# A change to a kernel

A Trainium2 kernel in raw Bass. Each change is traced through the code before it is run; then its result is given, and at the end why.

## The inputs

From the reference program:

~~~python
D_MODEL = 1024
BATCH = 1
SEQ = 512
DEPTH = 2
GRID_W = 64
CTX_LEN = 256
EPS = 1e-6
ATTN_Q_BLOCK = 128
NA_HEADS = 4
NA_HEAD_DIM = 64
NA_WIN_H = 8
NA_WIN_W = 16
NA_WIDTH = NA_HEADS * NA_HEAD_DIM
MLA_HEADS = 4
MLA_Q_RANK = 256
MLA_KV_RANK = 128
MLA_NOPE_DIM = 64
MLA_ROPE_DIM = 32
MLA_V_DIM = 64
MLA_WIDTH = MLA_HEADS * MLA_V_DIM
ROPE_THETA = 10000.0
GLA_HEADS = 4
GLA_DK = 64
GLA_DV = 128
GLA_KW = GLA_HEADS * GLA_DK
GLA_VW = GLA_HEADS * GLA_DV
GLA_GATE_RANK = 16
GLA_TAU = 16.0
GLA_CHUNK = 64
N_BRANCH = 3
N_EXPERTS = 16
EXPERT_FF = 1024
EC_CAPACITY = 2
IN_SIZES = (NA_WIDTH, NA_WIDTH, NA_WIDTH,
            MLA_Q_RANK, MLA_KV_RANK, MLA_ROPE_DIM,
            GLA_KW, GLA_KW, GLA_VW, GLA_GATE_RANK, GLA_GATE_RANK, GLA_VW,
            D_MODEL, D_MODEL, D_MODEL)
D_IN = sum(IN_SIZES)
kernel_name = 'hybrid_na_mla_gla_ec_diffusion_block'
_drawn_inputs = setup_inputs
def setup_inputs(seed: int = 0) -> dict:
    key = jax.random.key(seed)
    ks = iter(jax.random.split(key, 32))
    def nrm(shape, std):
        return jax.random.normal(next(ks), shape, jnp.float32) * std
    def gain(shape):
        return 1.0 + nrm(shape, 0.02)
    D = D_MODEL
    return {
        'x': nrm((BATCH, SEQ, D), 1.0),
        'c': nrm((BATCH, D), 1.0),
        'ctx': nrm((BATCH, CTX_LEN, D), 1.0),
        'c_ctx': nrm((D,), 1.0),
        'ada_w': nrm((DEPTH, D, 6 * D), 0.5 * D ** -0.5),
        'ada_b': nrm((DEPTH, 6 * D), 0.01),
        'norm1': gain((DEPTH, D)),
        'norm2': gain((DEPTH, D)),
        'w_in': nrm((DEPTH, D, D_IN), D ** -0.5),
        'na_rpb': nrm((DEPTH, NA_HEADS, 2 * NA_WIN_H - 1, 2 * NA_WIN_W - 1), 0.1),
        'mla_q_norm': gain((DEPTH, MLA_Q_RANK)),
        'mla_w_uq': nrm((DEPTH, MLA_Q_RANK, MLA_HEADS * (MLA_NOPE_DIM + MLA_ROPE_DIM)), MLA_Q_RANK ** -0.5),
        'mla_kv_norm': gain((DEPTH, MLA_KV_RANK)),
        'mla_w_ukv': nrm((DEPTH, MLA_KV_RANK, MLA_HEADS * (MLA_NOPE_DIM + MLA_V_DIM)), MLA_KV_RANK ** -0.5),
        'gla_w_af': nrm((DEPTH, GLA_GATE_RANK, GLA_KW), GLA_GATE_RANK ** -0.5),
        'gla_b_af': 1.0 + nrm((DEPTH, GLA_KW), 0.5),
        'gla_w_ab': nrm((DEPTH, GLA_GATE_RANK, GLA_KW), GLA_GATE_RANK ** -0.5),
        'gla_b_ab': 1.0 + nrm((DEPTH, GLA_KW), 0.5),
        'gla_o_norm': gain((DEPTH, GLA_DV)),
        'w_br_a': nrm((DEPTH, NA_WIDTH, D), NA_WIDTH ** -0.5),
        'w_br_b': nrm((DEPTH, MLA_WIDTH, D), MLA_WIDTH ** -0.5),
        'w_br_c': nrm((DEPTH, GLA_VW, D), GLA_VW ** -0.5),
        'w_out': nrm((DEPTH, D, D), D ** -0.5),
        'moe_router': nrm((DEPTH, D, N_EXPERTS), D ** -0.5),
        'moe_w_gate': nrm((DEPTH, N_EXPERTS, D, EXPERT_FF), D ** -0.5),
        'moe_w_up': nrm((DEPTH, N_EXPERTS, D, EXPERT_FF), D ** -0.5),
        'moe_w_down': nrm((DEPTH, N_EXPERTS, EXPERT_FF, D), EXPERT_FF ** -0.5),
        'final_norm': gain((D,)),
    }
def setup_inputs(seed=0):
    import zlib
    import numpy as np
    out = dict(_drawn_inputs(seed))
    spreads = {}
    factors = {'ada_b': 4.844,
     'norm1': 7.158,
     'norm2': 6.112,
     'na_rpb': 8.0,
     'mla_q_norm': 8.0,
     'mla_kv_norm': 8.0,
     'gla_o_norm': 8.0,
     'final_norm': 3.116}
    for name, (base, spread) in spreads.items():
        noise = np.random.default_rng([zlib.crc32(name.encode()), seed]).standard_normal(out[name].shape)
        drawn = base * np.exp(spread * noise) if base else spread * noise
        out[name] = __import__('jax').numpy.asarray(drawn.astype(out[name].dtype))
    for name, factor in factors.items():
        out[name] = (out[name] * factor).astype(out[name].dtype)
    return out
~~~

## The kernel

This version passes the check below. Parts that the changes do not touch are left out, as marked.

~~~python
from contextlib import ExitStack
import numpy as np
import concourse.bass as bass
from concourse import mybir
F32 = mybir.dt.float32
F32R = mybir.dt.float32r
ALU = mybir.AluOpType
ACT = mybir.ActivationFunctionType
AX_X = mybir.AxisListType.X
P = 128
D = 1024
KD = D // P
SEQ, CTX = 512, 256
TOK = SEQ + CTX
NT = TOK // P
CT = CTX // P
DEPTH = 2
# ... lines 18 to 21 left out
ROPE = 32
# ... lines 23 to 28 left out
E = 16
CAPL, CAPC = 2 * SEQ // E, 2 * CTX // E
GE = 4
# ... lines 32 to 36 left out
PAIR_SLOTS = 8
SLOTS_OF = (PAIR_SLOTS + 3, PAIR_SLOTS + 4)
# ... lines 39 to 43 left out
    return out
PAIR_STEPS = pair_steps()
PAIR_LOADS = [(j, matrix, kp) for what, j, kp in PAIR_STEPS for matrix in (("gate", "up") if what == "gu" else ("down",))]
# ... lines 47 to 52 stand in the diff
    what, j, kp = PAIR_STEPS[n]
    return (j - 1 if what == "gu" and kp == 0 and j else j + 1 if (what, j, kp) == ("down", GE - 2, 3) else None)
def used(j, matrix, half):
# ... lines 56 to 61 left out
PADW = 2 * GRID_W - 1
# ... lines 63 to 67 left out
FIRST_JOBS = 4
MIX = len(CHUNKS)
CHUNKS += tuple([(O_M + b * D + 256 * i, 256)] for i in range(KD // 2) for b in range(3))
# ... lines 71 to 76 stand in the diff
R_AB, R_N1, R_N2, R_C, R_CC, R_QN, R_KVN, R_ON, R_BF, R_BB, R_ALL = 0, 48, 56, 64, 72, 80, 82, 83, 84, 86, 88
def constants():
    k = np.zeros((P, K_ALL), np.float32)
# ... lines 80 to 90 left out
    for tile in range(SEQ // P):
        tok = tile * P + np.arange(P)
        for half, pos in enumerate((tok // GRID_W, tok % GRID_W)):
            ang = pos.astype(np.float32)[:, None] * inv
            at = tile * ROPE + half * 16
# ... lines 96 to 101 left out
def hybrid_kernel(nc, a, out):
    ctx = ExitStack()
    with ctx:
# ... lines 105 to 108 left out
        def sems(name):
            return [sem(f"{name}{l}") for l in range(DEPTH)]
        KB = 256
        with nc.sbuf_tensor("h_lo", [P, KD, TOK], F32R) as h_lo:
            pass
        x_sb = sb("x_sb", [P, NT, D])
        with (nc.sbuf_tensor("oT", [P, KD, TOK], F32) as oT, nc.sbuf_tensor("ring", [P, 2, 16 * KB], F32) as ring,
              nc.sbuf_tensor("arena", [P, 96 * KB], F32) as arena, nc.sbuf_tensor("hT", [P, KD, TOK], F32) as hT):
            pass
        with (nc.sbuf_tensor("oT_lo", [P, KD, TOK], F32R) as oT_lo, nc.sbuf_tensor("m_lo", [P, 2, MT, P], F32R) as m_lo,
              nc.sbuf_tensor("y_hi", [P, KD, TOK], F32R) as y_hi, nc.sbuf_tensor("oT_hi", [P, KD, TOK], F32R) as oT_hi,
              nc.sbuf_tensor("yT_lo", [P, KD, TOK], F32R) as yT_lo, nc.sbuf_tensor("m_hi", [P, MT, P], F32R) as m_hi,
              nc.sbuf_tensor("arena_88_96", [P, 8 * KB], F32), nc.sbuf_tensor("h_hi", [P, KD, TOK], F32R) as h_hi):
            pass
        with (nc.sbuf_tensor("oT_ring_r", [P, 56 * KB], F32R) as oT_ring_r, nc.sbuf_tensor("arena_r", [P, 96 * KB], F32R) as arena_r,
              nc.sbuf_tensor("hT_r", [P, 24 * KB], F32R) as hT_r):
# ... lines 125 to 127 left out
        cst = sb("cst", [P, K_ALL])
        vT = sb("vT", [P, R_ALL])
        silc = sb("silc", [P, 2, KD])
        group_sum = sb("group_sum", [P, 2])
        modT = [sb(f"modT{l}", [P, 48, 2]) for l in range(DEPTH)]
        ada_row = sb("ada_row", [P, 256])
        scl = sb("scl", [P, 2, KD, 2])
        router = sb("router", [P, KD + 1, E])
        st = sb("st", [P, 64])
# ... lines 137 to 142 left out
        with nc.sbuf_tensor("row_at", [P, 3 + 2 * GE], mybir.dt.uint32) as row_at:
# ... lines 144 to 146 left out
        oTf = oT[:, :, :].rearrange("p a b -> p (a b)")
# ... lines 148 to 150 left out
        def carve(flat, kb, *dims):
            n = int(np.prod(dims))
            v = flat[:, int(kb * KB):int(kb * KB) + n]
            if len(dims) == 1:
                return v
            names = "abcd"[:len(dims)]
            return v.rearrange(f"p ({' '.join(names)}) -> p {' '.join(names)}",
                               **{c: d for c, d in zip(names, dims)})
        ar = arena[:, :]
        ident = cst[:, K_ID:K_ID + P]
# ... lines 161 to 165 left out
        xn2 = carve(oTf, 0, NT, D)
        vecs = carve(hTf, 22, P)
# ... lines 168 to 216 left out
        ye_l, ye_c = carve(hTf, 6, 2, D), carve(hTf, 14, D)
        hid = carve(ringf, 0, D)
        g_act = carve(ringf, 7, 2, 512)
        sel_l, selw_l = carve(ringf, 11, 4, GE, CAPL), carve(ringf, 15, 4, GE, CAPL)
        sel_c, selw_c = carve(ringf, 19, CT, GE, CAPC), carve(ringf, 20, CT, GE, CAPC)
        selT_l, selT_c = carve(ringf, 21, 2, SEQ), carve(ringf, 25, CTX)
        gate5 = carve(ringf, 26, D)
        ring_rr = oT_ring_r[:, 24 * KB:56 * KB]
# ... lines 225 to 230 stand in the diff
        p_raw = [carve(ar, 8 * i, 2, D) for i in range(PAIR_SLOTS)]
        p_raw = [p_raw + [carve(oTf, 8 * i, 2, D) for i in range(3)],
                 p_raw + [carve(x_flat, 0, 2, D), carve(oTf, 0, 2, D), carve(ar, 74, 2, D), carve(ar, 82, 2, D)]]
        def raw_pair(l, g, i):
            return p_raw[l][(g * PER_TURN + i) % SLOTS_OF[l]]
        p_hidT, p_xg = carve(ar, 64, KD, CAPL), carve(ar, 66, KD, GE, CAPL)
        c_hidT, c_xg, c_act = carve(ar, 64, KD, ROWS), carve(ar, 67, KD, GE, ROWS), carve(ar, 79, 3, 512)
        fin_row = carve(ar, 90, D)
        fin = carve(ar, 4, SEQ // P, D)
        ps = [ctx.enter_context(nc.psum_tensor(f"ps{i}", [P, 512], F32)) for i in range(8)]
        rpb_scratch = [nc.dram_tensor(f"rpb_scratch{l}", [H * 15, PADW], F32, kind="Internal").ap()
                       for l in range(DEPTH)]
        mix_spill = [nc.dram_tensor(f"mix_spill{l}", [KD, P, 3, TOK], F32, kind="Internal").ap() for l in range(DEPTH)]
        xn2_spill = nc.dram_tensor("xn2_spill", [TOK, D], F32, kind="Internal").ap()
# ... lines 245 to 267 left out
        def ada_bank(h):
            return ps[7] if h >= ada_first("na") else ps[2 + h % 2]
        def ada_zeroed(h):
            return 1 + sum(h >= ada_first(stage) for stage in list(ADA)[1:])
        def late_sums(h):
            return ps[6 + h % 2][:, 0:256], ps[0][:, 0:4]
# ... lines 274 to 328 left out
        def mix_ended(l, stage, u):
            for place in (0, 1):
                at = mix_half(l, stage, u, place)
# ... lines 332 to 356 left out
        def beside_states(l, i, d):
            n, at, points = KD * len(projections(l)["og"]), 2 * i + d, 2 * KV_STEPS
# ... lines 359 to 382 left out
        vec_in, small_in, mla_in = sem("vec_in"), sem("small_in"), sem("mla_in")
# ... lines 384 to 386 left out
        vecs_up, vecs_ok = sem("vecs_up"), sem("vecs_ok")
        silu_ok, mod_ok, mod_late = sem("silu_ok"), sem("mod_ok"), sem("mod_late")
        nrm_ss, nrm_ms, nrm_root = sem("nrm_ss"), sem("nrm_ms"), sem("nrm_root")
        xn_ok = sem("xn_ok")
# ... lines 391 to 412 left out
        y_up, y_ok = sem("y_up"), sem("y_ok")
# ... lines 414 to 416 left out
        pair_in, p_used = [sem(f"pair_in{i}") for i in range(PAIR_SLOTS)] + first_and_pair_in, sem("p_used")
        xn2_out, slots_up, row_at_ok, xg_odd_ok, rows_in = (sem("xn2_out"), sem("slots_up"), sem("row_at_ok"), sem("xg_odd_ok"), sem("rows_in"))
        scattered, weights_ok = sem("scattered"), sem("weights_ok")
        sel_ok, selT_up, selT_ok = sem("sel_ok"), sem("selT_up"), sem("selT_ok")
        xg_up, xg_sum_ok = sem("xg_up"), sem("xg_sum_ok")
        gu_silu, hid_ok = sem("gu_silu"), sem("hid_ok")
# ... lines 423 to 426 left out
        turn_own = sem("turn_own")
# ... lines 428 to 430 left out
        NQ = [len(q_tiles(l)) for l in range(DEPTH)]
        UNITS = [H * n for n in NQ]
        NORMS = [n for l in range(DEPTH) for n in (NT, NQ[l])] + [SEQ // P]
# ... lines 434 to 447 left out
        def slot_row(g, j):
            at = 3 + GE * (g % 2) + j
            return row_at[:, at:at + 1]
        def x_back(ti):
            return pair_in[ti], 16 * slot_landings(DEPTH - 1, ti)
        def slot_landings(l, slot):
            loads = sum(len(range(slot, TURNS * PER_TURN, slots)) for slots in SLOTS_OF[:l] if slot < slots)
            return loads + max(1, LATE_SLOTS.count(slot)) + (1 if l and slot < NT else 0)
        def slot_count(l, j, slots):
# ... lines 457 to 462 stand in the diff
            eng.wait_ge(proj_dve, before("proj_dve", l) + n // 2)
        def units(l):
# ... lines 465 to 468 left out
        KV_STEPS = NCH - 1
        def before(name, l):
            if name in ATTENTION:
                return sum(ATTENTION[name](i // 2) for i in range(l))
            return sum(COUNTS[name](i) if callable(COUNTS[name]) else COUNTS[name] for i in range(l))
        ATTENTION = {n: lambda l: UNITS[l] for n in ("s_up", "s_max", "s_exp", "p_up", "p_dve", "sum_ok")}
        ATTENTION |= {"p_act": lambda l: H * (NT - CT), "p_lat": lambda l: H * (NT - CT), "o_up": lambda l: UNITS[l] // 2, "o_ok": lambda l: UNITS[l] // 2}
        TURNS = E // GE
# ... lines 477 to 535 left out
        def _(sp):
            sp.dma_start(cst[:, :], a["constants"]).then_inc(cst_in, 16)
            def chunk_load(l, m):
                if m >= 2:
                    sp.wait_ge(*chunk_used(l, m - 2))
                at = 0
# ... lines 542 to 557 left out
            def route_loads():
# ... lines 559 to 563 left out
                sp.wait_ge(y_ok, 2 * NQ[0])
# ... lines 565 to 571 left out
            def x_loaded(done):
                sp.dma_start(x_sb[:, 0:CT, :], a["ctx"][0].rearrange("(t p) d -> p t d", p=P)).then_inc(done, 16)
                sp.dma_start(x_sb[:, CT:NT, :], a["x"][0].rearrange("(t p) d -> p t d", p=P)).then_inc(done, 16)
            def chunks_and_rows(l):
# ... lines 576 to 583 left out
                else:
# ... lines 585 to 588 left out
                    for t in range(NT):
                        sp.dma_start(x_sb[:, t, :], x_acc[t * P:(t + 1) * P, :]).then_inc(x_back(t)[0], 16)
# ... lines 591 to 601 left out
            def pair_loads(l, g):
                for i, (j, matrix, kp) in enumerate(PAIR_LOADS):
                    n = g * PER_TURN + i
                    if n >= SLOTS_OF[l]:
                        sp.wait_ge(p_used, before("p_used", l) + PAIR_SLOTS + (n + 1 - SLOTS_OF[l]))
                    if l == 0 and n == PAIR_SLOTS:
                        sp.wait_ge(xn2_out, 16 * NT)
# ... lines 609 to 611 left out
                    if l == 0 and n == LOADS_AHEAD:
                        sp.wait_ge(rows_in, 48)
                    if l == 0 and n == SLOTS_OF[l]:
# ... lines 615 to 622 stand in the diff
                for b in range(3):
                    sp.dma_start(raw_weights(j)[:, w_tiles(b), :],
# ... lines 625 to 630 left out
                for done in mix_stored:
                    sp.wait_ge(done, before("mix_stored", l) + 8 * sum(job[3] <= j | 1 for job in mix_jobs(l)))
# ... lines 633 to 637 left out
            for l in range(DEPTH):
# ... lines 639 to 644 left out
                else:
                    sp.dma_start(x_sb[:, CT:NT, :], x_acc[CTX:TOK, :].rearrange("(t p) d -> p t d", p=P)).then_inc(x_in, 16)
# ... lines 647 to 650 left out
                sp.wait_ge(y_ok, before("y_ok", l) + 2 * NQ[l])
                for t in range(NT if l == 0 else 0):
                    sp.wait_ge(xn_ok, NORMS[0] + t + 1)
                    sp.dma_start(xn2_spill[t * P:(t + 1) * P, :], xn2[:, t, :]).then_inc(xn2_out, 16)
# ... lines 655 to 661 left out
        def _(pool):
            nc.gpsimd.memset(mst[:, :, :], 1.0)
            nc.gpsimd.memset(router[:, KD, :], 0.0).then_inc(p_used, PAIR_SLOTS)
            def rows_fetched(g):
                if g:
                    pool.wait_ge(xg_up, KD * g)
                for p in range(3):
                    pool.wait_ge(row_at_ok, 4 * g + p + 1)
                    nc.gpsimd.indirect_dma_start(g_rows[p], None, xn2_spill, bass.IndirectOffsetOnAxis(row_at[:, p:p + 1], 0)).then_inc(rows_in, 16)
            def rows_added(g, j):
# ... lines 672 to 674 left out
                nc.gpsimd.indirect_dma_start(x_acc, bass.IndirectOffsetOnAxis(slot_row(g, j)[0:ROWS, :], 0), ye[j][0:ROWS, :], None,
                                             compute_op=ALU.add).then_inc(scattered, 16)
            def rows_loaded(l):
                if l:
                    pool.wait_ge(lg_up, before("lg_up", l))
                rows = ((R_AB, 48, a["ada_b"][l]), (R_N1, 8, a["norm1"][l]), (R_N2, 8, a["norm2"][l]), (R_C, 8, a["c"][0]),
                        (R_CC, 8, a["c_ctx"]), (R_QN, 2, a["mla_q_norm"][l]), (R_KVN, 1, a["mla_kv_norm"][l]),
                        (R_ON, 1, a["gla_o_norm"][l]), (R_BF, 2, a["gla_b_af"][l]), (R_BB, 2, a["gla_b_ab"][l]))
                for r, n, src in rows:
                    pool.dma_start(vecs[r:r + n, :], src.rearrange("(r c) -> r c", c=P)).then_inc(vec_in, 16)
# ... lines 685 to 692 stand in the diff
                pool.wait_ge(gate_zero, before("gate_zero", l) + 1)
                for d, name in enumerate(("gla_w_af", "gla_w_ab")):
                    pool.dma_start(w_decay[RANK * d:RANK * d + RANK, d, :], a[name][l]).then_inc(small_in, 16)
# ... lines 696 to 700 left out
                for half in range(2):
                    for h in range(H):
                        src = bass.AP(rpb_scratch[l].tensor, (h * 15 + 1 - half) * PADW, [[1, 64], [PADW, 14], [1, 64]])
                        pool.dma_start(bias_raw[64 * half:64 * half + 64, h, :, :], src).then_inc(bias_in, 16)
# ... lines 705 to 713 left out
                if l == 0:
                    pool.wait_ge(xn2_out, 16 * NT)
# ... lines 716 to 718 left out
                    for g in range(TURNS):
                        rows_added(g, 0)
                        if g + 1 < TURNS:
# ... lines 722 to 728 stand in the diff
        def _(pe):
            mm, tr = nc.tensor.matmul, nc.tensor.transpose
            def modulation_products(events):
                for h, k in events:
                    alone = h >= ada_first("na")
# ... lines 734 to 740 stand in the diff
                        pe.wait_ge(ada_zero, ada_zeroed(h))
                        if h >= 2:
# ... lines 743 to 745 left out
                    elif (h % 2, k) == (0, 0):
# ... lines 747 to 753 left out
            def late_product(h):
# ... lines 755 to 757 left out
                w, to = late_home(h), late_sums(h)[0]
                for k in range(KD):
                    r = 32 * (k % ADA_COLS)
                    last = mm(to[r:r + 2, :], silc[:, :, k], w[:, k, :], start=k < ADA_COLS, stop=k >= KD - ADA_COLS)
                last.then_inc(ada_up, 1)
            def late_turned(h):
                pe.wait_ge(ada_copied, h + 1)
                pe.wait_ge(ada_raw, h)
                for c in range(2):
                    last = mm(late_sums(h)[1][:, 2 * c:2 * c + 2], ada_row[0:ADA_ROWS, tile(c)], group_sum[0:ADA_ROWS, :], start=True, stop=True)
                last.then_inc(ada_turned, 1)
            def late_products(hs):
                for i, h in enumerate(hs):
                    late_product(h)
                    if i:
                        late_turned(h - 1)
# ... lines 774 to 805 left out
            def mix_steps(l, stage, u, place):
                at = mix_half(l, stage, u, place)
# ... lines 808 to 823 left out
            def norm_and_first_jobs(l):
# ... lines 825 to 837 left out
                pe.wait_ge(xn_ok, sum(NORMS[:s + 1]))
# ... lines 839 to 852 left out
            def norm_transposes(l):
# ... lines 854 to 859 left out
                pe.wait_ge(xn_ok, sum(NORMS[:s + 1]))
# ... lines 861 to 871 left out
                for k in range(KD):
# ... lines 873 to 877 left out
                    if CTX_NORMS[s]:
                        if k >= 2:
                            pe.wait_ge(h_ctx, before("h_ctx", l) + k - 1)
                        for t in range(CT):
                            last = tr(ps[4 + k % 2][:, tile(t)], xn2[:, t, tile(k)], ident)
# ... lines 883 to 886 left out
            def modulation(l):
                pe.wait_ge(cst_in, 16)
# ... lines 889 to 895 stand in the diff
                    pe.wait_ge(ada_raw, ADA["first"])
            def gates(l):
# ... lines 898 to 910 left out
            def decay_logits(l, u):
                d, kt = u // 2, u % 2
                if u == 0:
                    jobs_done(pe, l, "ga")
                    pe.wait_ge(small_in, before("small_in", l) + 48)
# ... lines 916 to 1162 left out
            def route(l):
# ... lines 1164 to 1166 left out
                for t in q_tiles(l):
                    bank, at = (ps[2], t - CT) if t >= CT else (ps[3], t)
# ... lines 1169 to 1174 left out
                for t in q_tiles(l):
                    bank, r, at = (ps[1], 0, t - CT) if t >= CT else (ps[2], 0, t)
# ... lines 1177 to 1188 left out
                for t in q_tiles(l):
                    r, at = (0, t - CT) if t >= CT else (32, t)
# ... lines 1191 to 1196 left out
            def experts_in_groups(l):
# ... lines 1198 to 1258 left out
                def gather(g, dt):
                    if dt == 0:
                        pe.wait_ge(rows_in, 48 * g + 48)
                    if dt >= gather_banks(g):
                        pe.wait_ge(*scaled_by(g, dt - gather_banks(g)))
                    for p in range(3):
                        last = tr(ps[dt % gather_banks(g)][:, tile(p)], g_rows[p][:, tile(dt)], ident)
                    last.then_inc(xg_up, 1)
                def turn(g, first, final):
# ... lines 1268 to 1273 left out
                    for j in range(1, GE):
                        gate_up(g, j, first, final)
                        down(g, j - 1)
                        if j == 2 and not final:
                            pe.wait_ge(weights_ok, g + 2)
                            pe.wait_ge(row_at_ok, 4 * g + 8)
# ... lines 1280 to 1286 left out
                pe.wait_ge(row_at_ok, 4)
# ... lines 1288 to 1292 left out
            def experts_paired(l):
                nq = 2 * NQ[l]
                gelu_banks = [[ps[0], ps[1]], [ps[2], ps[3]]]
                def gate_up(g, n):
                    _, j, kp = PAIR_STEPS[n]
                    i = PAIR_LOADS.index((j, "gate", kp))
                    if kp == 0 and j >= 2:
                        pe.wait_ge(hid_ok, before("hid_ok", l) + g * 8 + (2 * (j - 2) + 2))
                    pair_arrived(l, g, i)
                    pair_arrived(l, g, i + 1)
                    for kk in range(2):
# ... lines 1304 to 1306 left out
                        for half in range(2):
                            bank = gelu_banks[j % 2][half]
# ... lines 1309 to 1313 left out
                def down(g, n):
# ... lines 1315 to 1321 left out
                    for kk in range(2):
# ... lines 1323 to 1325 left out
                        for half in range(2):
                            last = mm(ps[5][64 * half:64 * half + 64, :], p_hidT[:, k, :],
                                      raw_pair(l, g, i)[:, kk, 512 * half:512 * half + 512], start=k == 0, stop=k == KD - 1)
                    last.then_inc(p_used, 1)
                def hidden_there(g, j):
                    pe.wait_ge(hid_ok, before("hid_ok", l) + g * 8 + (2 * j + 2))
                    if j:
                        pe.wait_ge(hidT_act, before("hidT_act", l) + g * GE + j)
                def hidden_turned(j):
# ... lines 1335 to 1349 stand in the diff
                    if not first:
                        pe.wait_ge(x_ok, before("x_ok", l) + g * nq)
                    for p in range(2):
                        for t in range(4):
                            last = tr(ps[6 + p][:, tile(t)], selw_l[:, t, 2 * p:2 * p + 2, :].rearrange("p a b -> p (a b)"), ident)
                        last.then_inc(selT_up, 1)
                def scatter(g, q):
                    if q == 0:
                        pe.wait_ge(ye_ok, before("ye_ok", l) + g * 8 + 8)
                        pe.wait_ge(selT_ok, before("selT_ok", l) + g * 2 + 2)
# ... lines 1360 to 1365 left out
                def last_scatter(p, q):
                    m = p * nq + q
                    if q == 0:
                        pe.wait_ge(ye_ok, before("ye_ok", l) + (TURNS - 1) * 8 + 4 * p + 4)
                        pe.wait_ge(selT_ok, before("selT_ok", l) + (TURNS - 1) * 2 + 2)
                    if m >= 2:
                        pe.wait_ge(x_ok, before("x_ok", l) + (TURNS - 1) * nq + (m - 1))
                    t, cols = q_tiles(l)[q // 2], slice(512 * (q % 2), 512 * (q % 2) + 512)
                    mm(ps[6 + q % 2][:, :], selT_l[:, p, tile(t - CT)], ye_l[:, p, cols], start=True, stop=True).then_inc(sc_up, 1)
                def turn(g, first, final):
                    if not first:
                        pe.wait_ge(xg_sum_ok, before("xg_sum_ok", l) + g * KD + KD)
# ... lines 1378 to 1384 stand in the diff
                            hidden_turned(pair_turned_after(n))
                        if not first and n < nq:
                            scatter(g - 1, n)
                        if n == PAIR_SEL:
# ... lines 1389 to 1398 stand in the diff
                turn(TURNS - 1, False, True)
                for q in range(nq):
                    last_scatter(1, q)
            for l in range(DEPTH):
# ... lines 1403 to 1421 left out
        def _(act):
# ... lines 1423 to 1437 left out
            def copied(l, name, i, bank):
                _, _, width, kind, where, dst, scale = projections(l)[name][i]
                n = first_job(l, name) + i
                if n % 2 == 0:
                    act.wait_ge(proj_up, before("proj_up", l) + n + 1)
                    m, size = (dst.shape[0], where.stop - where.start) if kind == "F" else (P, width)
                    do(dst, bank[0:m, 0:size], ACT.Copy, scale=scale).then_inc(proj_act, 1)
# ... lines 1445 to 1450 left out
            def square(s, ti, junk):
                t = NT - NORMS[s] + ti
                do(junk[:, t - (CT if s == 2 * DEPTH else 0), :], x_sb[:, t, :], ACT.Square, accum_out=st[:, t:t + 1]).then_inc(nrm_ss, 1)
            def rooted(s, ti):
                t = NT - NORMS[s] + ti
                act.wait_ge(nrm_ms, sum(NORMS[:s]) + ti + 1)
# ... lines 1457 to 1509 left out
            def attention(l, i):
# ... lines 1511 to 1513 left out
                def exps(u):
# ... lines 1515 to 1521 left out
                    if t >= CT:
                        src = s_bias[:, u % 2, :] if i == 0 else ps[2 * (u % 2)][:, :]
# ... lines 1524 to 1541 left out
            def grouped(l):
# ... lines 1543 to 1564 left out
                def weights_kept(g):
# ... lines 1566 to 1568 left out
                    for j in range(GE):
                        w, at = slot_w[:, g % 2, j, :], 384 + 5 * (j // 2) + j
# ... lines 1571 to 1594 left out
            def paired(l):
# ... lines 1596 to 1606 left out
                def gathered(g, dt, ahead=False):
                    bank = ps[4 + dt % 4] if ahead else ps[dt % 4]
# ... lines 1609 to 1812 left out
        def _(dve):
# ... lines 1814 to 1826 left out
            def copied(l, name, i, bank):
                _, _, width, kind, where, dst, scale = projections(l)[name][i]
                n = first_job(l, name) + i
                if n % 2:
                    dve.wait_ge(proj_up, before("proj_up", l) + n + 1)
                    m, size = (dst.shape[0], where.stop - where.start) if kind == "F" else (P, width)
                    v.tensor_scalar(dst, bank[0:m, 0:size], scale, None, ALU.mult).then_inc(proj_dve, 1)
# ... lines 1834 to 1847 left out
            def mean(s, ti):
                t = NT - NORMS[s] + ti
                dve.wait_ge(nrm_ss, sum(NORMS[:s]) + ti + 1)
                v.tensor_scalar(st[:, 8 + t:9 + t], st[:, t:t + 1], 1.0 / D, EPS, ALU.mult, ALU.add).then_inc(nrm_ms, 1)
            def scaled(s, ti):
                t = NT - NORMS[s] + ti
                dve.wait_ge(nrm_root, sum(NORMS[:s]) + ti + 1)
# ... lines 1855 to 1860 stand in the diff
                if ti >= 1:
                    mean(s, ti - 1)
                if ti >= 2:
                    scaled(s, ti - 2)
            def normed_last(s):
                mean(s, NORMS[s] - 1)
                scaled(s, NORMS[s] - 2)
                scaled(s, NORMS[s] - 1)
            def modulation_rows(events):
                for h, k in events:
                    if k == KD - 1:
# ... lines 1872 to 1874 left out
                        v.tensor_copy(ada_row[0:ADA_ROWS, :], ada_bank(h)[0:ADA_ROWS, 0:256]).then_inc(ada_copied, 1)
# ... lines 1876 to 1892 left out
            def modulate(l):
                s = 2 * l + 1
                if CTX_NORMS[s]:
                    for k in range(KD):
                        dve.wait_ge(hc_up, KD * sum(CTX_NORMS[:s]) + k + 1)
# ... lines 1898 to 1996 left out
            def grouped(l):
# ... lines 1998 to 2022 left out
                def one_hot(g, first):
                    if not first:
                        dve.wait_ge(slots_up, 3 * g)
                    v.tensor_copy(turn_s[:, 0, :, :], slot[:, :, bass.ds(g * GE, GE)]).then_inc(turn_own, 1)
                    if first:
                        v.tensor_copy(turn_w[:, :, GE], cst[:, K_ROW:K_ROW + NT])
                    v.tensor_copy(turn_w[:, :, 0:GE], aff[:, :, bass.ds(g * GE, GE)]).then_inc(turn_own, 1)
                    dve.wait_ge(turn_own, before("turn_own", l) + g * 2 + 2)
# ... lines 2031 to 2035 left out
                def rows_found(g):
                    for p in range(3):
                        dve.wait_ge(slots_up, 3 * g + (3 if g else p + 1))
                        v.tensor_copy(row_at[:, p:p + 1], ps[slot_bank(g, p)][:, 388 + 5 * p:389 + 5 * p]).then_inc(row_at_ok, 1)
                    if g >= 2:
                        dve.wait_ge(scattered, 16 * GE * (g - 1))
                    for j in range(GE):
                        at = 388 + 5 * (j // 2)
                        v.tensor_copy(slot_row(g, j)[0:64, :], ps[slot_bank(g, j // 2)][64 * (j % 2):64 * (j % 2) + 64, at:at + 1])
                        last = v.tensor_copy(slot_row(g, j)[64:96, :], ps[slot_bank(g, 2)][32 * j:32 * j + 32, 398:399])
                    last.then_inc(row_at_ok, 1)
                def gathered(g, dt):
                    dve.wait_ge(xg_up, g * KD + (dt + 1))
# ... lines 2049 to 2073 left out
                turn(TURNS - 1, False, True)
# ... lines 2075 to 2077 left out
            def paired(l):
                q0, nq = q_tiles(l)[0], 2 * NQ[l]
                def hidden(g, j):
                    if j:
# ... lines 2082 to 2089 stand in the diff
                    for half in range(2):
                        cols = slice(512 * half, 512 * half + 512)
                        v.tensor_tensor(ye_l[r:r + 64, j // 2, cols], ps[5][64 * half:64 * half + 64, :],
                                        gate5[64 * half:64 * half + 64, cols], ALU.mult).then_inc(ye_ok, 1)
                def one_hot(g, first):
                    if not first:
                        dve.wait_ge(selT_up, before("selT_up", l) + g * 2)
                    v.tensor_copy(turn_s[:, 0, q0:NT, :], slot[:, q0:NT, bass.ds(g * GE, GE)]).then_inc(turn_own, 1)
                    v.tensor_copy(turn_s[:, 1, q0:NT, :], aff[:, q0:NT, bass.ds(g * GE, GE)]).then_inc(turn_own, 1)
                    dve.wait_ge(turn_own, before("turn_own", l) + g * 3 + 2)
                    for t in range(q0, NT):
# ... lines 2101 to 2106 stand in the diff
                        last = v.tensor_tensor(selw_l[:, t - CT, :, :], sel_l[:, t - CT, :, :],
                                               turn_s[:, 1, t, :].unsqueeze(2).to_broadcast([P, GE, CAPL]), ALU.mult)
                    last.then_inc(sel_ok, 1)
                def added(g, q):
                    t, cols = q_tiles(l)[q // 2], slice(512 * (q % 2), 512 * (q % 2) + 512)
                    dve.wait_ge(sc_up, before("sc_up", l) + g * nq + (q + 1))
                    v.tensor_tensor(x_sb[:, t, cols], x_sb[:, t, cols], ps[6 + q % 2][:, :], ALU.add).then_inc(x_ok, 1)
                def last_added(p, q):
                    t, cols = q_tiles(l)[q // 2], slice(512 * (q % 2), 512 * (q % 2) + 512)
                    dve.wait_ge(sc_up, before("sc_up", l) + (TURNS - 1 + p) * nq + (q + 1))
                    v.tensor_tensor(x_sb[:, t, cols], x_sb[:, t, cols], ps[6 + q % 2][:, :], ALU.add).then_inc(x_ok, 1)
                def turn(g, first, final):
                    for n, (what, j, kp) in enumerate(PAIR_STEPS):
# ... lines 2120 to 2125 left out
                        if final and PAIR_EARLY <= n < PAIR_EARLY + nq:
                            last_added(0, n - PAIR_EARLY)
                        if not final and n == PAIR_NEXT_SEL:
# ... lines 2129 to 2134 stand in the diff
                for g in range(1, TURNS - 1):
                    turn(g, False, False)
                turn(TURNS - 1, False, True)
                dve.wait_ge(small_in, before("small_in", DEPTH) + 16)
# ... lines 2139 to 2142 left out
                normed_last(2 * l + 2)
            cleared(ps[2], ps[3])
            dve.wait_ge(cst_in, 16)
# ... lines 2146 to 2152 stand in the diff
                        normed_behind(0, ti)
                    normed_last(0)
# ... lines 2155 to 2160 left out
                biased(l, slice(0, 16))
# ... lines 2162 to 2440 left out
~~~

## The check

Each version is built for the chip and then run in the instruction-level simulator with its race detector on. The run must end, and the outputs must be finite and agree with the reference within bounds. A version can fail by a data race, a semaphore race, a deadlock, NaN or inf, wrong values, a read of memory that it has not written, or a refusal by the build. The simulator fills memory that was never written with NaN and refuses most reads of bytes that still belong to an earlier tile.

## Change 1, to the kernel above

~~~diff
--- before.py
+++ after.py
@@ -47,6 +47,7 @@
 PER_TURN = len(PAIR_LOADS)
 PAIR_SEL, PAIR_NEXT_SEL, PAIR_GATHER = 9, 14, len(PAIR_STEPS) - D // P
 PAIR_EARLY = 20
+PAIR_ROWS = 16
 def pair_used(what, j):
     return PAIR_SLOTS + PAIR_LOADS.index((j, "up" if what == "gu" else "down", 3)) + 1
 def pair_turned_after(n):
@@ -71,6 +72,7 @@
 K_ID, K_TRI, K_IOTA, K_WIN, K_COS, K_SIN, K_ONE, K_ROW = 0, 128, 384, 448, 512, 640, 768, 896
 K_ALL = K_ROW + NT
 LG_ROWS = 32 * 3 + E
+PAIRED_AT = (128, 192)
 ADA_COLS = 4
 ADA_ROWS = 32 * (ADA_COLS - 1) + 2
 LAT, CX = slice(CTX, TOK), slice(0, CTX)
@@ -225,6 +227,7 @@
         g_sel = carve(ring_rr, 11, 4, GE, CAPL), carve(ring_rr, 19, CT, GE, CAPC)
         g_selT = carve(ring_rr, 21, 2, SEQ), carve(ring_rr, 25, CTX)
         g_hid = carve(ringf, 0, 512)
+        p_rows = [carve(oTf, 8, D), carve(oTf, 12, D)]
         g_rows = [carve(ringf, 2, D), carve(ringf, 6, D), carve(ar, 85, D)]
         ye = [carve(hTf, 4 * j, D) for j in range(GE)]
         aff, slot = carve(hTf, 21, NT, E), carve(hTf, 21.5, NT, E)
@@ -457,6 +460,12 @@
             return sum(1 for k in range(KD) if k % slots == j % slots) * l + j // slots + 1
         def tile(t):
             return slice(t * P, (t + 1) * P)
+        def turned_columns(h, c):
+            return slice(c, 2 * P, 2) if h >= 24 and 24 <= 2 * (h % 24) < 40 else tile(c)
+        def by_pairs(row, pieces):
+            return row.rearrange("q (a p b) -> q a p b", a=pieces, b=2)
+        def in_pairs(row, pieces):
+            return row.rearrange("q (a b p) -> q a p b", a=pieces, b=2)
         def jobs_done(eng, l, name):
             n = last_job(l, name)
             eng.wait_ge(proj_act, before("proj_act", l) + (n + 1) // 2)
@@ -615,8 +624,12 @@
                         for t in range(NT):
                             sp.dma_start(x_acc[t * P:(t + 1) * P, :], x_sb[:, t, :]).then_inc(x_kept, 16)
                     src = a["moe_w_" + matrix][l, bass.ds(g * GE + j, 1), kp * 256:kp * 256 + 256, :]
-                    sp.dma_start(raw_pair(l, g, i), src.rearrange("e (k p) n -> p (e k) n", p=P)
-                                 ).then_inc(pair_in[n % SLOTS_OF[l]], 16)
+                    src = src.rearrange("e (p k) n -> p (e k) n" if l else "e (k p) n -> p (e k) n", p=P)
+                    sp.dma_start(raw_pair(l, g, i), src).then_inc(pair_in[n % SLOTS_OF[l]], 16)
+                    if l and n == SLOTS_OF[l] - 1:
+                        sp.wait_ge(xn_ok, sum(NORMS[:2 * l + 2]))
+                        for t in range(CT, NT):
+                            sp.dma_start(xn2_spill[t * P:(t + 1) * P, :], xn2[:, t, :]).then_inc(xn2_out, 16)
             def merge_load(l, j):
                 if j >= W_SLOTS:
                     sp.wait_ge(m_ok, before("m_ok", l) + 3 * NSEG[l] * (j - W_SLOTS + 1))
@@ -685,8 +698,11 @@
             for l in range(DEPTH):
                 if l == 0:
                     rows_loaded(l)
-                pool.dma_start(router[:, 0:KD, :], a["moe_router"][l].rearrange("(k p) e -> p k e", p=P)
-                               ).then_inc(small_in, 16)
+                if l == 0:
+                    pool.dma_start(router[:, 0:KD, :], a["moe_router"][l].rearrange("(k p) e -> p k e", p=P)).then_inc(small_in, 16)
+                else:
+                    pool.dma_start(router[:, 0:KD, :].rearrange("p (a b) e -> p a b e", b=2),
+                                   a["moe_router"][l].rearrange("(a p b) e -> p a b e", b=2, p=P)).then_inc(small_in, 16)
                 if l:
                     pool.wait_ge(ye_ok, before("ye_ok", l))
                 nc.gpsimd.memset(w_decay[0:2 * RANK, :, :], 0.0).then_inc(gate_zero, 1)
@@ -722,7 +738,12 @@
                             rows_fetched(g + 1)
                         for j in range(1, GE):
                             rows_added(g, j)
-            pool.wait_ge(y_ok, before("y_ok", DEPTH))
+            pool.wait_ge(xn2_out, 16 * NT + 16 * (NT - CT))
+            for g in range(1, TURNS):
+                pool.wait_ge(xg_up, before("xg_up", DEPTH - 1) + KD * g)
+                pool.wait_ge(row_at_ok, 4 * TURNS + g)
+                for p in range(2):
+                    nc.gpsimd.indirect_dma_start(p_rows[p], None, xn2_spill, bass.IndirectOffsetOnAxis(row_at[:, p:p + 1], 0)).then_inc(rows_in, 16)
             fn = a["final_norm"]
             pool.dma_start(fin_row, bass.AP(fn.tensor, fn.offset, [[0, P], [1, D]])).then_inc(small_in, 16)
         @block.tensor
@@ -734,7 +755,7 @@
                     if k is None:
                         pe.wait_ge(ada_copied, h + 1)
                         for c in range(2):
-                            last = tr(ada_bank(h)[:, 256 + P * c:256 + P * c + ADA_ROWS], ada_row[0:ADA_ROWS, tile(c)], ident[0:ADA_ROWS, 0:ADA_ROWS])
+                            last = tr(ada_bank(h)[:, 256 + P * c:256 + P * c + ADA_ROWS], ada_row[0:ADA_ROWS, turned_columns(h, c)], ident[0:ADA_ROWS, 0:ADA_ROWS])
                         last.then_inc(ada_turned, 1)
                         continue
                     if k == 0:
@@ -889,7 +910,12 @@
                 pe.wait_ge(vec_in, before("vec_in", l) + 160)
                 if l:
                     pe.wait_ge(ye_ok, before("ye_ok", l))
-                tr(ps[1][:, 0:R_ALL], vecs[0:R_ALL, :], ident[0:R_ALL, 0:R_ALL]).then_inc(vecs_up, 1)
+                last = tr(ps[1][:, 0:R_ALL], vecs[0:R_ALL, :], ident[0:R_ALL, 0:R_ALL])
+                for b in range(2 * l):
+                    for half in range(2):
+                        last = mm(ps[1][64 * half:64 * half + 64, PAIRED_AT[b]:PAIRED_AT[b] + R_ALL // 2], vecs[0:R_ALL, b:P:2],
+                                  ident[0:R_ALL, half:R_ALL:2], start=True, stop=True)
+                last.then_inc(vecs_up, 1)
                 if l == 0:
                     pe.wait_ge(silu_ok, 1)
                     modulation_products(ada_events("first", 0, 1))
@@ -1335,15 +1361,30 @@
                     for k in range(KD):
                         last = tr(ps[4][:, k * CAPL:(k + 1) * CAPL], hid[0:CAPL, tile(k)], ident[0:CAPL, 0:CAPL])
                     last.then_inc(hidT_up, 1)
-                def gather(g, dt, ahead=False):
-                    bank = ps[4 + dt % 4] if ahead else ps[dt % 4]
+                def first_gather(dt):
                     if dt == 0:
-                        pe.wait_ge(turn_own, before("turn_own", l) + g * 3 + 3)
+                        pe.wait_ge(turn_own, before("turn_own", l) + 3)
+                    if dt >= 4:
+                        pe.wait_ge(xg_sum_ok, before("xg_sum_ok", l) + (dt - 3))
+                    for t in range(4):
+                        last = mm(ps[4 + dt % 4][:, 0:GE * CAPL], xn2[:, CT + t, tile(dt)],
+                                  sel_l[:, t, :, :].rearrange("p a b -> p (a b)"), start=t == 0, stop=t == 3)
+                    last.then_inc(xg_up, 1)
+                def rows_found(g):
+                    pe.wait_ge(turn_own, before("turn_own", l) + g * 3 + 3)
+                    pe.wait_ge(selT_ok, before("selT_ok", l) + g * 2)
+                    for p in range(2):
+                        for t in range(4):
+                            last = mm(ps[6][:, p:p + 1], sel_l[:, t, 2 * p:2 * p + 2, :].rearrange("p a b -> p (a b)"), cst[:, K_ROW + CT + t:K_ROW + CT + t + 1],
+                                      start=t == 0, stop=t == 3)
+                    last.then_inc(slots_up, 1)
+                def rows_turned(g, dt):
+                    if dt == 0:
+                        pe.wait_ge(rows_in, 48 * TURNS + 32 * g)
                     if dt >= 4:
                         pe.wait_ge(xg_sum_ok, before("xg_sum_ok", l) + g * KD + (dt - 3))
-                    for t in range(4):
-                        last = mm(bank[:, 0:GE * CAPL], xn2[:, CT + t, tile(dt)],
-                                  sel_l[:, t, :, :].rearrange("p a b -> p (a b)"), start=t == 0, stop=t == 3)
+                    for p in range(2):
+                        last = tr(ps[dt % 4][:, tile(p)], p_rows[p][:, tile(dt)], ident)
                     last.then_inc(xg_up, 1)
                 def selection_turned(g, first):
                     pe.wait_ge(sel_ok, before("sel_ok", l) + g + 1)
@@ -1378,7 +1419,7 @@
                     for n, (what, j, kp) in enumerate(PAIR_STEPS):
                         if first and n < 4:
                             for dt in ((0, 1, 2), (3, 4), (5, 6), (7,))[n]:
-                                gather(0, dt, ahead=True)
+                                first_gather(dt)
                             pe.wait_ge(xg_sum_ok, before("xg_sum_ok", l) + 2 * n + 2)
                         (gate_up if what == "gu" else down)(g, n)
                         if pair_turned_after(n) is not None:
@@ -1389,10 +1430,12 @@
                             selection_turned(g, first)
                         if final and PAIR_EARLY <= n < PAIR_EARLY + nq:
                             last_scatter(0, n - PAIR_EARLY)
+                        if not final and n == PAIR_ROWS:
+                            rows_found(g + 1)
                         if not final and n >= PAIR_GATHER:
                             if n == PAIR_GATHER:
                                 pe.wait_ge(hid_ok, before("hid_ok", l) + g * 8 + 8)
-                            gather(g + 1, n - PAIR_GATHER)
+                            rows_turned(g + 1, n - PAIR_GATHER)
                 turn(0, True, False)
                 for g in range(1, TURNS - 1):
                     turn(g, False, False)
@@ -1855,6 +1898,8 @@
                 link(v.reciprocal(st[:, 24 + t:25 + t], st[:, 16 + t:17 + t]))
                 if s == 2 * DEPTH:
                     v.scalar_tensor_tensor(fin[:, ti, :], x_sb[:, t, :], st[:, 24 + t:25 + t], fin_row, ALU.mult, ALU.mult).then_inc(fin_ok, 1)
+                elif s == 3:
+                    v.tensor_scalar(in_pairs(xn2[:, t, :], KD // 2), by_pairs(x_sb[:, t, :], KD // 2), st[:, 24 + t:25 + t], None, ALU.mult).then_inc(xn_ok, 1)
                 else:
                     v.tensor_scalar((xn2 if s % 2 else xn1)[:, t, :], x_sb[:, t, :], st[:, 24 + t:25 + t], None, ALU.mult).then_inc(xn_ok, 1)
             def normed_behind(s, ti):
@@ -2082,8 +2127,8 @@
                         dve.wait_ge(hidT_up, before("hidT_up", l) + g * GE + j)
                     for half in range(2):
                         dve.wait_ge(gu_silu, before("gu_silu", l) + g * 8 + (2 * j + half + 1))
-                        v.tensor_tensor(hid[0:CAPL, 512 * half:512 * half + 512], g_act[64:128, half, :],
-                                        ps[2 * (j % 2) + half][64:128, :], ALU.mult).then_inc(hid_ok, 1)
+                        v.tensor_tensor(in_pairs(hid[0:CAPL, 512 * half:512 * half + 512], 2), by_pairs(g_act[64:128, half, :], 2),
+                                        by_pairs(ps[2 * (j % 2) + half][64:128, :], 2), ALU.mult).then_inc(hid_ok, 1)
                 def results(g, j):
                     dve.wait_ge(p_used, before("p_used", l) + g * PER_TURN + pair_used("down", j))
                     r = 64 * (j % 2)
@@ -2101,6 +2146,9 @@
                         last = v.tensor_tensor(sel_l[:, t - CT, :, :], iota[:, 0:CAPL].unsqueeze(1).to_broadcast([P, GE, CAPL]),
                                                turn_s[:, 0, t, :].unsqueeze(2).to_broadcast([P, GE, CAPL]), ALU.is_equal)
                     last.then_inc(turn_own, 1)
+                def rows_kept(g):
+                    dve.wait_ge(slots_up, 4 * TURNS + g)
+                    v.tensor_copy(row_at[:, 0:2], ps[6][:, 0:2]).then_inc(row_at_ok, 1)
                 def weighted(g):
                     dve.wait_ge(turn_own, before("turn_own", l) + g * 3 + 3)
                     for t in range(q0, NT):
@@ -2129,6 +2177,8 @@
                             one_hot(g + 1, False)
                         if not final and n == PAIR_NEXT_SEL + 1:
                             weighted(g + 1)
+                        if not final and n == PAIR_ROWS:
+                            rows_kept(g + 1)
                 one_hot(0, True)
                 weighted(0)
                 turn(0, True, False)
@@ -2146,7 +2196,16 @@
             for l in range(DEPTH):
                 q0 = q_tiles(l)[0]
                 dve.wait_ge(vecs_up, before("vecs_up", l) + 1)
-                v.tensor_copy(vT[:, :], ps[1][:, 0:R_ALL]).then_inc(vecs_ok, 1)
+                if l == 0:
+                    v.tensor_copy(vT[:, :], ps[1][:, 0:R_ALL]).then_inc(vecs_ok, 1)
+                else:
+                    for r in (slice(0, R_AB + 24), slice(R_AB + 40, R_N2), slice(R_N2 + 8, R_ALL)):
+                        v.tensor_copy(vT[:, r], ps[1][:, r])
+                    for r, n in ((R_AB + 24, 16), (R_N2, 8)):
+                        for b in range(2):
+                            at = PAIRED_AT[b] + r // 2
+                            last = v.tensor_copy(vT[:, r + b:r + n:2], ps[1][:, at:at + n // 2])
+                    last.then_inc(vecs_ok, 1)
                 dve.wait_ge(vecs_ok, before("vecs_ok", l) + 1)
                 if l == 0:
                     for ti in range(NT):
~~~

### Trace

1. The diff, hunk by hunk.
- Constants `PAIR_ROWS = 16`, `PAIRED_AT = (128, 192)`.
- `p_rows`: oTf 8 to 12 and 12 to 16 KiB.
- `turned_columns`, `by_pairs`, `in_pairs`.
- SP: layer 1 weights as `(p k)`; after load n = 11, `xn2` tiles 2 to 5 go to `xn2_spill`, incrementing `xn2_out`.
- Pool: layer 1 router order; indirect row fetches into `p_rows`, with waits on `xn2_out`, `xg_up`, `row_at_ok`, raising `rows_in`.
- PE: ada transposes with stepped columns; extra products in ps[1]; `first_gather`, `rows_found` (ps[6], `slots_up`), `rows_turned` (ps[0..3], `xg_up`).
- DVE: `xn2` and `hid` in pair order, `rows_kept` (`slots_up` to `row_at_ok`), `vT` rebuilt for layer 1.

2. Does the weight order match the operands? `"e (p k) n -> p (e k) n"` puts row 256kp + 2p + kk on partition p, slot kk. `in_pairs` places source 256a + 2p + b at 256a + 128b + p, so `tile(2a+b)` transposed has feature 256a + 2p + b on partition p. With `KD // 2` = 4 pieces, 4 × 256 = 1024. For `hid`, each half has 512 = 2 × 256, and `g_act` and PSUM are read with the same view. Down row kp, kk meets k = 2kp + kk. The order agrees for gate, up and down, while layer 0 keeps `(k p)`.

3. Is the `hid` operand legal? The destination has three free dimensions [256,2], [1,128], [128,2]. The Trainium skill, on DVE scalar operands, names the tensor_tensor layout as three 3-D patterns, and on SBUF the partition comes from dim 0 with its own channel count. Three free dimensions fit. Only one input is in PSUM, and both inputs start at partition 64.

4. Router: `"(a p b) e -> p a b e"` gives feature 256a + 2p + b at k = 2a + b, which matches step 2. Row KD is untouched.

5. Norm and bias vectors. The product gives out[64·half + q, i] = `vecs[half + 2i, b + 2q]`. For norm2, element 256a + 2p + b with p = 64·half + q lies in row R_N2 + 2a + half, column 2q + b. Its index i is R_N2/2 + a, and `at = PAIRED_AT[b] + r // 2` picks it. Columns 128 to 171 and 192 to 235 are clear of 0 to 87. The `vT` slices cover 0–23, 24–39, 40–55, 56–63, 64–87, so nothing stays unwritten. Each product has its own start, and clearing bits leaves the transposed data alone. `vecs_up` is on the last PE product, and matmuls complete in order.

6. Ada columns: `h >= 24 and 24 <= 2 * (h % 24) < 40` is h 36 to 43, with `slice(c, 2P, 2)` of 128 columns. Does `late_turned`, which keeps `tile(c)`, handle any of those h? The stage lists are left out, so this stays open and carries no verdict.

7. Spill. SP waits `xn_ok` for 6 + 6 + 6 + 4 = 22 and adds 4 × 16 to `xn2_out`. Pool waits 96 + 64 = 160 before overwriting `p_rows`, which are `xn2` tiles 2 and 3. Could `first_gather` still read them? For g = 1 Pool also waits `xg_up` at before + 8, all eight first gathers. For g = 2 it waits +16, after `rows_turned(1, 7)`. Slot `carve(oTf, 0, 2, D)` ends at 8 KiB, where `p_rows` begin. These overwrites are ordered.

8. `rows_in`: layer 0 gives 3 × 16 per turn, 192 in all, the same as `48 * TURNS`. Layer 1 turn g adds 32, and PE waits 192 + 32g: 224, 256, 288. It agrees.

9. `row_at_ok`: layer 0 `rows_found(g)` increments three times in its p loop and once by `last.then_inc(row_at_ok, 1)`: 4 per turn, 16 over four turns. `rows_kept(1..3)` raises it to 17, 18, 19. Pool waits `4 * TURNS + g` = 17, 18, 19. This constant is right for this semaphore.

10. `slots_up`: does `dve.wait_ge(slots_up, 4 * TURNS + g)` fit its own count? The layer 0 PE increments are left out, but the consumers are printed. DVE `rows_found(g)` waits `3 * g + (3 if g else p + 1)`: 1, 2, 3 for turn 0, then 6, 9, 12. `one_hot(g)` waits `3 * g` for everything of the earlier turns. Could there be four per turn? Then the wait for 6 in turn 1 would be met after two increments of that turn, before the third slot group that `rows_found` reads, and this layer 0 code passes the race detector. The count is therefore three per turn, 12 after layer 0.

11. Layer 1 increments: the new PE `rows_found` has one `last.then_inc(slots_up, 1)` per call, called at n = 16 for g + 1 = 1, 2, 3. The values reached are 13, 14, 15. Nothing else printed raises it in the paired layer.
DVE at n = 16 of turn 0 calls `rows_kept(1)` and waits for 16 + 1 = 17, with 13 present. Even the final total of 15 is too low.

12. Can PE still move on to supply more? `rows_found(2)` is in turn 1. In turn 0 PE reaches n = `PAIR_GATHER`, waits for `hid_ok` of all four experts, and then `rows_in` 224. DVE is parked at step 16, so it writes no later `hid` and no `row_at_ok` 17. Pool waits for that 17 and never fetches. The three engines wait on one another, and `slots_up` stays at 13.

13. Remaining places. ps[6]: `rows_found` waits `selT_ok` at before + 2g, so the selection transposes of the previous turn have been read. `sel_l` is complete by `turn_own` before + 3g + 3. The next ps[6] writer, `scatter(g, 0)`, waits `ye_ok`, which DVE raises after `rows_kept`. Ps[0..3] in `rows_turned` follow the wait on all eight `hid_ok`. PSUM is read by DVE with a uint32 destination in SBUF, as in layer 0's `row_at` copies. No space changes, since `p_rows` only names existing bytes.

14. Weighing. The layout permutation closes on the printed lines, apart from the unseen late ada stages, which could only yield wrong values at the end. The `slots_up` threshold is too high on every schedule, by four, and is met in layer 1's first turn before any output. Row number 4 per turn belongs to `row_at_ok`, not `slots_up`. The forecast is that DVE waits for 17 for ever and the run deadlocks.

Verdict before the run: it deadlocks (chance of passing: 4 in 100).

### Result

The version deadlocked.

~~~text
DeadlockException: Deadlock detected!
simulate(): machine quiescent with 11 timeline(s) still parked — deadlock:
  Core 0: DVE waits for PE, PE waits for DVE.
  Core 0: DVE is stuck at I-22243 (TensorCopy, kernel.py:2151): slots_up (Sem232) is 13 and must be >= 17. PE I-14766 (Matmult, kernel.py:1378) would add 1, but comes 241 instructions after I-14480, where PE is stuck; 1 more instruction would add to it. What has yet to be added would bring it only to 15.
  Core 0: PE is stuck at I-14480 (EventSemaphore, just before kernel.py:1353): ye_ok (Sem247) is 34 and must be >= 36. DVE I-22245 (TensorTensor, kernel.py:2137) would add 1, but comes 1 instruction after I-22243, where DVE is stuck; 29 more instructions would add to it.
  Core 0: PL is stuck at I-1499 (RegisterMove, just before kernel.py:746): row_at_ok (Sem233) is 16 and must be >= 17. DVE I-22243 (TensorCopy, kernel.py:2151) would add 1, but DVE is stuck at it; 2 more instructions would add to it.
  Core 0: SP is stuck at I-861 (DMACopy, kernel.py:628): p
~~~

## Trying a fix

Steps 10 to 12 found this fault. `rows_kept` asks `slots_up` for 17, written `4 * TURNS + g`; it stands at 13 and could reach only 15. Pool's `row_at_ok` 17 and PE's `ye_ok` 36 hang on DVE. The base must be `3 * TURNS`.

~~~diff
--- before.py
+++ after.py
@@ -2148,5 +2148,5 @@
                     last.then_inc(turn_own, 1)
                 def rows_kept(g):
-                    dve.wait_ge(slots_up, 4 * TURNS + g)
+                    dve.wait_ge(slots_up, 3 * TURNS + g)
                     v.tensor_copy(row_at[:, 0:2], ps[6][:, 0:2]).then_inc(row_at_ok, 1)
                 def weighted(g):
~~~

The wait becomes 13, 14 and 15, exactly the values the three `rows_found` calls reach, so DVE copies `row_at` after the matching products. Pool keeps its right base of 4 per turn. The row fetches, `rows_turned` and the final turn then run for the first time. The remaining risk is a hidden wrong value, mainly in the left-out late ada stages, where `late_turned` keeps `tile(c)`, or a race around `p_rows`; the printed waits cover the latter. Chance of passing: 85 in 100.

The patched version gave wrong values.

~~~text
output 0 (1, 512, 1024): relative error 3.929e-01 (under 2e-2 is asked for); farthest at (0, 306, 372): -6.921290874481201 for 13.065461158752441
~~~

### A second try, on top of the first

The run now ends, so the first fault is gone; a second one that it hid shows as a relative error of 3.929e-01. The change puts feature 256a + 2p + b on partition p in column 2a + b for layer 1's second norm, in `xn2`, `vT`, the router and the weights. Its shift and scale come from h 36 to 43. `modulation_products` turns `ada_row` through `turned_columns(h, c)`, but `late_turned` also turns `ada_row` and still takes `tile(c)`, which puts feature 128c + p of the chunk there. Likely some of these h take the late way; the stage lists are left out. Their shift and scale then meet other features. A repair must give both ways one order. `turned_columns` returns `tile(c)` for all other h, so nothing else moves.

~~~diff
--- before.py
+++ after.py
@@ -786,5 +786,5 @@
                 pe.wait_ge(ada_raw, h)
                 for c in range(2):
-                    last = mm(late_sums(h)[1][:, 2 * c:2 * c + 2], ada_row[0:ADA_ROWS, tile(c)], group_sum[0:ADA_ROWS, :], start=True, stop=True)
+                    last = mm(late_sums(h)[1][:, 2 * c:2 * c + 2], ada_row[0:ADA_ROWS, turned_columns(h, c)], group_sum[0:ADA_ROWS, :], start=True, stop=True)
                 last.then_inc(ada_turned, 1)
             def late_products(hs):
~~~

For h 36 to 43 the late product now places column 2p + c of the chunk on partition p, matching `vT` and `xn2`. Both slices name 128 columns, so shapes, counts and space stay as they were. The norm vectors, router, row fetches and hidden order were recounted and agree. The risk is that no late h lies in that range, which would leave this patch without effect and the fault in a left-out line. Chance of passing: 86 in 100.

The patched version passed the check.

The last run confirms both hunks together. That some late h lie in 36 to 43 was inferred from left-out stage lists; since this line alone changed between wrong values and a pass, the run bears it out, though not which h. The `slots_up` hunk alone ended the deadlock. The patch cures both faults, adds no order and gives up no part of the change; the patched version was not run on a chip.

## Why change 1 failed

A threshold on a semaphore is the sum of that semaphore's own increments. The rule comes from the code: `rows_found` and `one_hot` in layer 0 count three per turn. Before the change no printed line of layer 1 waited on `slots_up`, so no base was needed.

The second fault's rule is also from the code: whichever helper turns a chunk `h` of `ada_row` must give it the feature order in which that chunk is read. While layer 1 kept `tile(c)` on both ways, they agreed.

A chip would hang on the first fault too, since the Trainium skill's page Debugging Trainium Hangs lists unsatisfiable semaphore waits as a cause.

The trace in hindsight. Steps 10 and 11 decided the deadlock and hold, and step 9's count for `row_at_ok` is confirmed by the message.

Step 12 is false in where PE stops: it gets neither to the wait for all four experts' `hid_ok` nor to `rows_in` 224. PE is stuck before them, on `ye_ok`, likely in `down`, whose wait is left out. So only DVE and PE wait on each other, as the message says; Pool waits for DVE, but PE does not yet wait for Pool.

Step 10 inferred the layer 0 count from its consumers, as PE's increments are left out; the reported 13 agrees.

Step 6 asked the right question about `late_turned` and left it open. The deadlock hid the answer: with the wait mended and `tile(c)` kept, the run gave wrong values, and with `turned_columns(h, c)` the patched version passed. Step 14 rightly named the late ada stages as a source of wrong values.

To carry over. When a later layer starts waiting on a semaphore that an earlier layer used, derive the base from that semaphore's own increments or its printed consumers, not from a neighbour's: here `row_at_ok` has four per turn and `slots_up` three. When a layout change edits one transpose helper, check each sibling that can turn the data whose readers changed order.
